# A change to a kernel

A Trainium2 kernel in raw Bass. Each change is traced through the code before it is run; then its result is given, and at the end why.

## The inputs

From the reference program:

~~~python
D_MODEL = 2048
BATCH = 1
SEQ = 256
DEPTH = 2
CHUNK = 64
Q_BLOCK = 128
N_A = DEPTH // 2
N_B = DEPTH - N_A
PLE_DIM = 256
RMS_EPS = 1e-6
NEG_INF = -1e30
SB_HEAD_DIM = 128
SB_HEADS = D_MODEL // SB_HEAD_DIM
SB_WIDTH = SB_HEADS * SB_HEAD_DIM
QK_NOPE_DIM = 128
QK_ROPE_DIM = 64
V_HEAD_DIM = 128
MLA_HEADS = D_MODEL // V_HEAD_DIM
Q_LORA_RANK = D_MODEL // 4
KV_LORA_RANK = D_MODEL // 4
MLA_WIDTH = MLA_HEADS * V_HEAD_DIM
QK_HEAD_DIM = QK_NOPE_DIM + QK_ROPE_DIM
ROPE_THETA = 10000.0
DEPTH_2 = 1
MIX_WIDTH = D_MODEL
ATTN_WIDTH = MIX_WIDTH // 2
CONV_WIDTH = MIX_WIDTH - ATTN_WIDTH
N_HEADS = 8
HEAD_DIM = ATTN_WIDTH // N_HEADS
QK_DIM = HEAD_DIM // 2
CONV_K = 3
D_FF = ((8 * D_MODEL + 3 * 256 - 1) // (3 * 256)) * 256
N_BUCKETS = 32
MAX_DISTANCE = 128
NORM_EPS = 1e-6
SUBLN_EPS = 1e-5
IN_COLS = 3 * ATTN_WIDTH + 3 * CONV_WIDTH
_drawn_inputs = setup_inputs
def setup_inputs(seed=0):
    out = dict(first_inputs(seed))
    for name, value in second_inputs(seed + 1).items():
        if name != "x":
            out[name + "_2"] = value
    return out
def setup_inputs(seed=0):
    import zlib
    import numpy as np
    out = dict(_drawn_inputs(seed))
    spreads = {}
    factors = {'lambda_q2_2': 8.0,
     'lambda_k2_2': 8.0,
     'subln_gain_2': 31.068,
     'conv_norm_gain_2': 22.538,
     'norm_ffn_post_2': 2.675,
     'lambda_q1_2': 64.0,
     'lambda_k1_2': 8.0}
    for name, (base, spread) in spreads.items():
        noise = np.random.default_rng([zlib.crc32(name.encode()), seed]).standard_normal(out[name].shape)
        drawn = base * np.exp(spread * noise) if base else spread * noise
        out[name] = __import__('jax').numpy.asarray(drawn.astype(out[name].dtype))
    for name, factor in factors.items():
        out[name] = (out[name] * factor).astype(out[name].dtype)
    return out
~~~

## The kernel

This version passes the check below. Parts that the changes do not touch are left out, as marked.

~~~python
import itertools
import math
from collections import deque
from contextlib import ExitStack
from dataclasses import dataclass, field
import numpy as np
import concourse.bass as bass
from concourse import mybir
F32 = mybir.dt.float32
F32R = mybir.dt.float32r
BF16 = mybir.dt.bfloat16
ALU = mybir.AluOpType
ACT = mybir.ActivationFunctionType
AX = mybir.AxisListType
P = 128
S = 256
D = 2048
KD = D // P
# ... lines 19 to 27 left out
CONST = ["ident", "flip", "tri", "ones", "perm", "mask", "cos", "sin", "negones"]
# ... lines 29 to 34 left out
APART = (("mixpost", 7),)
XPARTS = ((0, 2), (2, 4), (4, 8), (8, 12), (12, 16))
QBLOCKS = ((0, P), (P, 384))
class Signals:
    def __init__(self):
        self.count, self.when, self.final = {}, {}, False
    def begin(self, final):
        self.count, self.final = {}, final
    def ev(self, sem, *names, by=1):
        n = self.count.get(sem, 0) + by
        self.count[sem] = n
        for name in names:
            self.when[name] = (sem, n)
        return sem, by
    def now(self, sem):
        return sem, self.count.get(sem, 0)
    def at(self, *name):
        return self.when[name] if self.final else None
# ... lines 53 to 55 left out
    def wait_ge(self, *tokens):
        for token in tokens:
            if token is not None and self.seen.get(token[0], 0) < token[1]:
                self.seen[token[0]] = token[1]
                self.e.wait_ge(*token)
# ... lines 61 to 66 left out
class Group:
# ... lines 68 to 75 left out
    per: int = 2
    natural: bool = False
    view: object = None
    scale: float = 1.0
    norm: str = ""
    silu: bool = False
    tmp: bool = False
    tmp0: int = 0
# ... lines 84 to 89 stand in the diff
    k0: int = 0
    war: tuple = ()
    fed: int = 0
    banks: list = field(default_factory=list)
# ... lines 94 to 96 left out
    def pairs(self):
        return (self.nt + 1) // 2
    def width(self, p):
        return min(2, self.nt - 2 * p)
class Plan:
# ... lines 102 to 104 left out
        self.groups, self.chunks = {}, []
        self.bank = {}
        self.ring = 0
        self.split = self.split_lo = 0
    def put(self, kind, *args, makes=()):
        self.steps.append((kind, *args))
        self.made.update(makes)
# ... lines 112 to 128 left out
        while name not in self.made:
# ... lines 130 to 145 left out
    def begin(self, g, banks=None):
        nb = 2 if g.natural else (g.nt + 1) // 2 * (1 if g.one else 2)
        g.banks = banks or self.take(nb)
        g.bank_war = {b: self.bank.get(b) for b in g.banks}
        if g.name in self.groups:
            raise ValueError(f"two groups named {g.name}")
        self.groups[g.name] = g
    def feed(self, g):
        ci = g.fed
        ks = g.kts[ci:ci + (1 if ci < g.ones else g.per)]
        g.fed += len(ks)
        w = g.nt * P
        if g.view:
            parts = [p for j, k in enumerate(ks) for p in g.view(j, k)]
        else:
            parts = [(0, len(ks) * w, g.src[ks[0] * P:(ks[-1] + 1) * P, g.c0:g.c0 + w]
                      .rearrange("(c p) n -> p c n", p=P))]
        i = len(self.chunks)
        self.chunks.append((parts, len(ks) * w))
        g.chunks.append(i)
        self.splits(i + AHEAD - 1)
        for k in ks:
            self.need((*g.x, k))
        self.put("chunk", i, g.name, ci, ks, 0)
        self.turn(self.bg)
        self.put("chunk", i, g.name, ci, ks, 1)
        self.turn(self.fg)
        self.turn(self.bg)
    def rest(self, g):
        while g.fed < len(g.kts):
            self.feed(g)
    def dense(self, g, banks=None):
# ... lines 178 to 180 left out
        kind = "nat" if g.natural else "tmp" if g.tmp else "evict"
# ... lines 182 to 186 left out
def build(nc, a, cst, onehot, gains, lams, out):
    ctx = ExitStack()
    with ctx:
# ... lines 190 to 202 left out
        SL = [R1 + 32768 + 18432 * s for s in range(2)]
# ... lines 204 to 208 left out
        T = at_("T", [P, KD, S], F32, SL[0])
# ... lines 210 to 239 left out
        C, off = {}, 0
# ... lines 241 to 249 left out
        SQ = sb("SQ", [P, 2, S])
        ACC = sb("ACC", [P, 2, S])
# ... lines 252 to 257 left out
        SM = sb("SM", [P, 16])
        TMPG = [sb(f"TMPG{i}", [P, 2, S]) for i in range(2)]
        if pos[0] > 229344:
            raise ValueError(f"SBUF over by {pos[0] - 229344}")
        ps = ctx.enter_context(nc.psum_tensor("ps", [P, 8, 512], F32))
# ... lines 263 to 265 left out
        dense_done, turned, summed_sq, attended = sem("dense_done"), sem("turned"), sem("summed_sq"), sem("attended")
        hi_ready, copied, x_high, squared, act_att = (sem(n) for n in ("hi_ready", "copied", "x_high", "squared",
                                                                      "act_att"))
        lo_ready, evicted, x_low, added, dve_att, small = (sem(n) for n in ("lo_ready", "evicted", "x_low", "added",
# ... lines 270 to 276 left out
        ev, at, now = sig.ev, sig.at, sig.now
        def gain(name, c, n=1):
            return GAIN[:, GCOL[name] + c:GCOL[name] + c + n]
# ... lines 280 to 287 left out
        def goal(g, p):
            if g.tmp:
                return TMPG[g.tmp0 + p][:, :, :]
            dst = g.dst[:, 2 * p:2 * p + g.width(p), :]
# ... lines 292 to 297 stand in the diff
                  "mixpost": 7, "ffnpre": 7}
        NDIM = {"ckv": 512, "cq": 512, "conv": 1024}
        def ordered(total):
            pl = Plan()
            pl.total = total
            K16 = list(range(KD))
            def task(*units):
                return deque(u if isinstance(u, tuple) else (None, u) for u in units)
            def do(kind, *args, makes=(), frees=(), bank=()):
                def unit():
                    pl.put(kind, *args, *[pl.bank.get(b) for b in bank], makes=makes)
                    for b, name in frees:
                        pl.bank[b] = name
                return unit
            def both(*units):
                def unit():
                    for u in units:
                        u()
                return unit
            def xfetch(c):
                return do("xfetch", c, makes=[("xcopy", c)], bank=[4 + c // 2 % 2],
                          frees=[(4 + c // 2 % 2, ("xcopy", c))])
            def xgain(c):
                return do("xgain", c, makes=[("h0", c), ("h0", c + 1)])
            def square(norm, i):
                return do("square", norm, i, makes=[("sq", norm, i)])
            def addsq(norm, i):
                return do("addsq", norm, i)
            def rstd(norm, cols=False, b=6):
                units = [do("ones", norm, b, bank=[b], frees=[(b, ("rs", norm))]), do("rstd", norm, b,
                                                                                      makes=[("rs", norm)])]
# ... lines 329 to 342 stand in the diff
            pl.fg.append(task(*units))
            setup = [(("sqx",), None), None, both(*rstd("pre0")), None, None, None, rcols("pre0"),
                     do("gain1", bank=[7], frees=[(7, ("gain1",))]), do("consts"),
                     do("biasrow", bank=[6], frees=[(6, ("biasrow",))], makes=[("bv",)]),
                     do("lam_dot"), None,
                     do("lam_all", bank=[7], frees=[(7, ("lam",))], makes=[("lam",)]),
                     do("ptiles", 0, bank=[7], frees=[(7, ("ptr", 0))], makes=[("p", 0)])]
# ... lines 350 to 364 left out
            for j in range(4):
# ... lines 366 to 373 left out
                head(f"q{j}", 512 * j, qT[s], war, scale=P ** -0.5, norm=norm, late=not j,
                     ones=0 if j else 2)
# ... lines 376 to 378 left out
                if j == 0:
                    pl.put("late_scale", "q0", "pre0", False)
                    pl.put("late_scale", "k0", "pre0", False)
                pl.bg.append(att_a(2 * j))
                pl.bg.append(att_a(2 * j + 1))
                head(f"g{j}", 3 * D + 512 * j, gT[s], war, norm="pre0", silu=True)
                pl.made.add(("g", "A", j))
# ... lines 386 to 392 stand in the diff
                        pl.dense(g)
                    elif n_ == 0:
                        pl.begin(g)
                        pl.begin(gs[1])
                        for _ in range(2):
                            pl.feed(g)
                            pl.feed(g)
                            pl.feed(gs[1])
                    if norm == "mixpost" and n_ < 2:
                        pl.rest(g)
                    pl.evict(g)
                    for i in range(t0 // 2, (t0 + nt) // 2):
# ... lines 405 to 411 stand in the diff
                    u = [do("res", norm, c, n, war)]
                    if n_:
                        c0, n0 = RESB[n_ - 1]
                        u.append(do("res_low", norm, c0, n0, makes=[(*made, c0 + q) for q in range(n0)]))
                    units.append(both(*u))
                units.append(do("res_low", norm, KD - 2, 2, makes=[(*made, KD - 2), (*made, KD - 1)]))
                return units
            def tail(l, w_out, xs, x, wpp, wpg, nextnorm):
                norm = f"post{l}"
                outproj(f"out{l}_", w_out, K16, xs, x, T, norm)
# ... lines 422 to 436 left out
                units = residual(norm, pl.o_read, ("xs", l))
# ... lines 438 to 466 left out
            wait_next = (("next", 0, 3, 1), None)
            pl.bg.append(task(wait_next, None, both(*rstd("kv")), None, None, None, rcols("kv")))
            pl.fg.append(task(*[do("hb", c, pl.xs_read, makes=[("hb", c), ("hb", c + 1)]) for c in range(0, KD, 2)]))
            def latent(name, src, xs, x, war):
# ... lines 471 to 480 left out
                units = [None, None, both(*rstd(name)), None]
# ... lines 482 to 588 left out
            pl.fg.append(task(do("conv", 1, 0), do("conv", 1, 1, makes=[("conv", 1, 1)]), both(*rstd("conv", b=7)),
                              *[both(*([do("cnorm", c, pl.xs_read)] if c < 8 else []),
                                     *([do("cnorm_low", c - 2, makes=[("o2", 6 + c), ("o2", 7 + c)])] if c else []))
                                for c in range(0, 10, 2)]))
# ... lines 593 to 598 stand in the diff
            wg, wu, wdn = a["w_gate_2"][0], a["w_up_2"][0], a["w_down_2"][0]
            acts_war = pl.last_chunk()
            def up(f, f0):
# ... lines 602 to 605 left out
                pl.fg.append(task(ups[0], both(ups[1], low[0]), low[1]))
# ... lines 607 to 648 left out
            units = []
# ... lines 650 to 665 left out
        steps, groups, chunks = plan.steps, plan.groups, plan.chunks
# ... lines 667 to 670 left out
        def sq_source(norm, i):
            if norm == "pre0":
                return tiles(xT, 2 * i), ("xcopy", 2 * i)
            if norm in ("post0", "post1", "mixpost"):
                out_ = {"post0": "out0_", "post1": "out1_", "mixpost": "out2_"}[norm]
                n_, t0 = next((n_, t0) for n_, (t0, nt) in enumerate(blocks_of(norm)) if t0 <= 2 * i < t0 + nt)
# ... lines 677 to 685 left out
            return tiles(xT, 2 * i), ("xres", "mixpost", max(2 * i, 1))
        def slot_of(kind, p):
            return (p // 2) % 2, 2 * (p % 2)
        def rope_tiles(which):
            return [KR[:, :]] if which == "kr" else [qR[which % 2][:, i, :] for i in range(2)]
        def tensor_engine(e):
# ... lines 692 to 697 stand in the diff
            def chunk(i, name, ci, ks, part):
                g = groups[name]
                n = len(ks) * g.nt * P
                hi = WH[:, i % NSPL, 0:n].rearrange("p (c n) -> p c n", c=len(ks))
                lo = WL[:, i % NSPL, 0:n].rearrange("p (c n) -> p c n", c=len(ks))
                first, last = ci == 0, i == g.chunks[-1]
                pe.wait_ge(at("lo", i))
                if g.natural:
                    b = g.banks[0]
# ... lines 707 to 719 left out
                    if part:
                        m.then_inc(*ev(dense_done, ("used", i), *([("full", name, 0)] if last else [])))
                    return
                js, ts_ = range(len(ks)), range(g.nt)
                slow = not last and (g.slow or not first)
                order = list(itertools.product(js, ts_)) if slow else [(j, t) for t in ts_ for j in js]
                for j, t in order[part * len(order) // 2:(part + 1) * len(order) // 2]:
                    b, k = g.banks[t // 2 if g.one else t], ks[j]
                    if first and j == 0 and g.bank_war[b]:
                        pe.wait_ge(at(*g.bank_war[b]))
                    pe.wait_ge(at(*g.x, k))
# ... lines 731 to 737 stand in the diff
                        m = mm(o, wl, g.xs[:, k, 0:S])
                    else:
# ... lines 740 to 747 stand in the diff
                for j in range(nb):
                    vc = (vi + j) * P
                    mm(ps[:, 6 + j, P:S], Vn[slot][:, 1, vc:vc + P], F1[:, j, S:384], True)
                    m = mm(ps[:, 6 + j, 0:S], Vn[slot][:, 0, vc:vc + P], F1[:, j, 0:S])
                m.then_inc(*ev(attended, ("pv", kind, p)))
            def turn(j):
                tr(ps[:, 6 + j, 0:P], F2[:, j, 0:P])
                tr(ps[:, 6 + j, P:S], F2[:, j, P:S])
                return tr(ps[:, 6 + j, S:384], F2[:, j, S:384])
# ... lines 757 to 762 stand in the diff
                elif kind == "xfetch":
                    c, war = args
                    b = 4 + c // 2 % 2
                    part = next(m for m, (c0, c1) in enumerate(XPARTS) if c0 <= c < c1)
                    pe.wait_ge(at("in", f"x{part}"), at(*war) if war else None)
                    for j in range(2):
                        for t in range(2):
                            m = tr(ps[:, b, j * S + t * P:j * S + (t + 1) * P], XN[:, t, (c + j) * P:(c + j + 1) * P])
                    m.then_inc(*ev(turned, ("xt", c)))
                elif kind == "ones":
                    norm, b, war = args
                    i = LASTSQ[norm]
                    apart = (norm, i) in APART
                    pe.wait_ge(at(*war) if war else None, at("in", "cst"), at("acc", norm, i - apart))
                    if not apart:
                        pe.wait_ge(at("folded", norm))
                        mm(ps[:, b, 0:S], C["ones"], ACC[:, 0, :], True).then_inc(*ev(summed_sq, ("ones", norm)))
# ... lines 780 to 788 stand in the diff
                    rs = normed(norm)
                    tr(ps[:, 7, 0:P], rs[:, 0:P])
                    tr(ps[:, 7, P:S], rs[:, P:S]).then_inc(*ev(turned, ("trc", norm)))
                elif kind == "gain1":
                    pe.wait_ge(at(*args[0]), at("in", "gain1"))
                    tr(ps[:, 7, 0:NROW2], GN[0:NROW2, 1, :]).then_inc(*ev(turned, ("tgain1",)))
                elif kind == "biasrow":
                    pe.wait_ge(at(*args[0]), at("in", "oh"), at("in", "rb"), at("in", "mr"))
                    mm(ps[0:8, 6, 0:384], RB[:, :], OH[:, :], True)
                    mm(ps[0:8, 6, 0:384], C["ones"][0:1, 0:8], MR[:, :]).then_inc(*ev(turned, ("tbias",)))
                elif kind == "lam_all":
                    pe.wait_ge(at(*args[0]), at("lamv",))
                    mm(ps[:, 7, 0:3], C["ones"][0:1, :], LS[:, 4:7], True).then_inc(*ev(turned, ("tlam",)))
# ... lines 802 to 860 left out
                elif kind == "c_scores":
# ... lines 862 to 869 left out
                    m.then_inc(*ev(attended, ("scores", "C", hd)))
                elif kind == "c_turn":
                    hd, = args
                    pe.wait_ge(at("probs", "C", hd))
                    turn(0).then_inc(*ev(attended, ("turned", "C", hd)))
                elif kind == "c_pv":
                    hd, = args
                    pe.wait_ge(at("weights", "C", hd), at("ready", f"vc{hd // 4}", 0))
                    pv("C", hd // 4, hd % 4, 1, hd)
                elif kind == "c_ones":
                    hd, = args
                    pe.wait_ge(at("csq", hd))
                    mm(ps[:, 7, 0:S], C["ones"], F2[:, 0, 0:S], True).then_inc(*ev(attended, ("cones", hd)))
# ... lines 883 to 888 left out
                elif kind == "rows":
                    m_, w6, w7 = args
                    pe.wait_ge(at(*w6), at(*w7), at("xres", "mixpost", KD - 2))
# ... lines 892 to 895 left out
        def scalar_engine(e):
            ac = Waits(e)
            table = [0]
            def act(o, i, f, **kw):
                need = 1 if f in (ACT.Exp, ACT.Ln) else 2 if f in (ACT.Silu, ACT.Sigmoid) else table[0]
                if need == 1 and table[0] != 1:
                    e.preload_act_table_set("natural_log_exp_and_others")
                table[0] = need
                return e.activation(o, i, f, **kw)
# ... lines 905 to 908 left out
            sq_free, acc_free = [None], [None]
            def softmax_exp(b0, n, scale, p, kind):
                for j in range(n):
                    for q, (c0, c1) in enumerate(QBLOCKS):
                        cc = 2 * q + j
                        m = e.activation(F2[:, j, c0:c1], ps[:, b0 + j, c0:c1], ACT.Exp, bias=SM[:, 4 + cc:5 + cc],
                                         scale=scale, accum_out=SM[:, 8 + cc:9 + cc])
                m.then_inc(*ev(act_att, ("exps", kind, p)))
            for kind, *args in steps:
                if kind == "split_hi":
                    i, = args
                    n = chunks[i][1]
                    ac.wait_ge(at("raw", i), at("used", i - NSPL) if i >= NSPL else None)
# ... lines 922 to 927 stand in the diff
                        ac.wait_ge(at("full", g.name, p))
                        for name in g.war:
                            ac.wait_ge(at(*name, g.tmp0 + p) if g.tmp else at(*name))
                        if g.one:
                            act(dst, ps[:, b, :].rearrange("p (a b) -> p a b", a=2), ACT.Copy).then_inc(
                                *ev(copied, ("free", g.name, p), ("ready", g.name, p)))
                            continue
                        act(dst, ps[:, b:b + n, S:2 * S], ACT.Copy).then_inc(*ev(copied, ("half", g.name, p)))
# ... lines 936 to 940 left out
                elif kind == "nat":
                    g = groups[args[0]]
                    b = g.banks[0]
                    ac.wait_ge(at("full", g.name, 0), *[at(*name) for name in g.war])
# ... lines 945 to 950 left out
                    m.then_inc(*ev(copied, ("free", g.name, 0), ("ready", g.name, 0)))
                elif kind == "xfetch" and args[0] >= 4:
                    c = args[0]
                    ac.wait_ge(at("xt", c))
                    act(tiles(xT, c), ps[:, 4 + c // 2 % 2, :].rearrange("p (j s) -> p j s", j=2), ACT.Copy).then_inc(
                        *ev(x_high, ("xcopy", c)))
                elif kind == "xgain":
                    c, = args
                    ac.wait_ge(at("xcopy", c), at("gain0",))
# ... lines 960 to 965 stand in the diff
                    dst = SQ if i else ACC
                    ac.wait_ge(at(*ready), at(*sq_free[0]) if i and sq_free[0] else None,
                               at(*acc_free[0]) if not i and acc_free[0] else None)
                    act(dst[:, :, :], src, ACT.Square).then_inc(
                        *ev(squared, ("sq", norm, i), *([("acc", norm, 0)] if not i else [])))
                    if i:
                        sq_free[0] = ("acc", norm, i)
                elif kind == "rstd":
# ... lines 974 to 976 left out
                    ac.wait_ge(at("ones", norm), at("eps",))
                    act(RW, ps[:, b, 0:S], ACT.Ln, scale=1.0 / NDIM.get(norm, D), bias=EPS[:, :]).then_inc(
                        *ev(squared, ("ln", norm)))
                    ac.wait_ge(now(squared))
                    act(rs[:, :], RW, ACT.Exp, scale=-0.5).then_inc(*ev(squared, ("rs0", norm)))
# ... lines 982 to 988 left out
                elif kind == "lam_dot":
                    ac.wait_ge(at("lamdot",))
                    act(LS[:, 2:4], LS[:, 0:2], ACT.Exp).then_inc(*ev(squared, ("lamexp",)))
                elif kind == "ptiles":
                    l = args[0]
                    ac.wait_ge(at("ptr", l), at(*args[1]) if l else None)
                    act(CQ[:, 0:2, 0:S], TMP[0][:, :, :], ACT.Copy).then_inc(*ev(x_high, ("xhi", "p", l)))
                elif kind == "a_exp":
# ... lines 997 to 1001 left out
                    act(F1[:, :, :], F1[:, :, :], ACT.Exp, scale=-1.0).then_inc(*ev(act_att))
# ... lines 1003 to 1008 left out
                elif kind == "gated":
# ... lines 1010 to 1012 left out
                    act(OB[:, 2 * p:2 * p + 2, 0:S], TMP[p % 2][:, :, :], ACT.Copy).then_inc(
# ... lines 1014 to 1019 left out
                elif kind == "b_turn":
                    p, = args
                    ac.wait_ge(at("turned", "B", p), at("pv", "B", p - 1) if p else at("pv", "A", 7))
                    act(F1[:, :, :], ps[:, 6:8, 0:384], ACT.Copy).then_inc(*ev(act_att, ("weights", "B", p)))
                elif kind == "c_soft":
                    hd, = args
                    exp_table()
                    ac.wait_ge(at("negmax", "C", hd), at("cdone", hd - 1) if hd else at("turned", "B", 7))
                    softmax_exp(6, 2, 1.0, hd, "C")
                elif kind == "c_turn":
                    hd, = args
                    ac.wait_ge(at("turned", "C", hd), at("cdone", hd - 1) if hd else at("pv", "B", 7))
                    act(F1[:, 0, :], ps[:, 6, 0:384], ACT.Copy).then_inc(*ev(act_att, ("weights", "C", hd)))
                elif kind == "c_pv":
                    hd, = args
                    pv_ = backwards(halves(ps[:, 6, 0:S]))
                    ac.wait_ge(at("pv", "C", hd))
                    act(halves(F2[:, 0, 0:S]), pv_, ACT.Square).then_inc(*ev(act_att, ("csq", hd)))
                    act(halves(F2[:, 1, 0:S]), pv_, ACT.Copy).then_inc(*ev(act_att, ("ccopy", hd)))
                elif kind == "c_rstd":
# ... lines 1040 to 1042 left out
                    act(F1[:, 1, 0:S], F1[:, 0, 0:S], ACT.Ln).then_inc(*ev(act_att))
                    ac.wait_ge(now(act_att))
                    act(F2[:, 0, 0:S], F1[:, 1, 0:S], ACT.Exp, scale=-0.5).then_inc(*ev(act_att, ("crs0", hd)))
                elif kind == "c_norm":
# ... lines 1047 to 1052 stand in the diff
                    for c in (2 * i, 2 * i + 1):
                        m = act(T[:, c, :], T[:, c, :], ACT.Copy, scale=gain(norm, c))
                    m.then_inc(*ev(x_high, ("tgain", norm, i)))
                elif kind == "res":
# ... lines 1057 to 1059 left out
                    if norm == "mixpost":
# ... lines 1061 to 1064 left out
                    m.then_inc(*ev(x_high, ("xhi", norm, c)))
                elif kind == "sigm":
                    l, m_ = args
                    for n_ in range(2):
                        ac.wait_ge(at("sum", f"pg{l}_{m_}", n_))
# ... lines 1070 to 1072 left out
                elif kind == "next":
# ... lines 1074 to 1078 left out
                    act(H[:, c + 1, 0:S], xT[:, c + 1, :], ACT.Copy, scale=gain(name, c + 1)).then_inc(
# ... lines 1080 to 1082 left out
                    ac.wait_ge(at(*(sq_free[0] if i else acc_free[0])))
                    act(dst[:, :, :], tiles(xT, c), ACT.Square).then_inc(
# ... lines 1085 to 1087 left out
                elif kind == "hb":
# ... lines 1089 to 1091 left out
                    act(O[:, c + 1, 0:S], xT[:, c + 1, :], ACT.Copy, scale=gain("pre1", c + 1)).then_inc(
                        *ev(x_high, ("xhi", "hb", c)))
                elif kind == "lat_high":
# ... lines 1095 to 1097 left out
                    act(dst[:, c:c + 2, 0:S], TMP[c // 2][:, :, :], ACT.Copy).then_inc(*ev(x_high, ("xhi", name, c)))
                elif kind == "cnorm":
                    c, war = args
                    ac.wait_ge(at("cn", c), at(*war))
                    act(O[:, 8 + c:10 + c, 0:S], TMP[c // 2 % 2][:, :, :], ACT.Copy).then_inc(
                        *ev(x_high, ("xhi", "cn", c)))
                elif kind == "conv":
# ... lines 1105 to 1107 left out
                    ac.wait_ge(at(*ready), at(*(sq_free[0] if i else acc_free[0])))
                    act((SQ if i else ACC)[:, :, :], src, ACT.Square).then_inc(
# ... lines 1110 to 1112 left out
                elif kind == "up":
# ... lines 1114 to 1116 left out
                    act(ACTS[:, k:k + 2, 0:S], TMPG[n_][:, :, :], ACT.Copy).then_inc(*ev(x_high, ("xhi", "up", f, n_)))
                elif kind == "rows_out":
                    m_, = args
                    ac.wait_ge(at("trow", m_), at("used", plan.h3_read))
                    act(XNAT[:, :, 512 * m_:512 * m_ + 512], ps[:, 6:8, :], ACT.Copy).then_inc(
                        *ev(copied, ("rowed", m_)))
                elif kind == "down":
# ... lines 1124 to 1126 left out
                    for t in range(2):
                        ac.wait_ge(at("dsum", m_, t), now(squared))
                        act(TMP[t].ap().rearrange("p a b -> p (a b)"), T2[:, t, 512 * m_:512 * m_ + 512], ACT.Square,
                            accum_out=SM[:, 4 * t + m_:4 * t + m_ + 1]).then_inc(*ev(squared, ("dsq", m_, t)))
                elif kind == "last_norm":
                    ac.wait_ge(at("rowsum",))
                    act(SM[:, 12:14], SM[:, 8:10], ACT.Ln, scale=1.0 / D, bias=EPS[:, :]).then_inc(*ev(squared))
                    ac.wait_ge(now(squared))
                    act(RC[:, :], SM[:, 12:14], ACT.Exp, scale=-0.5).then_inc(*ev(squared, ("rs0", "ffnpost")))
        def scalar_loads(e):
            e.dma_start(GN[:, 0, :], gains[0:P, :]).then_inc(*ev(landed["gain0"], ("in", "gain0"), by=16))
        def vector_engine(e):
# ... lines 1139 to 1147 left out
            def newton(o, v, w, done):
                stt(w, o, -0.5, o, ALU.mult, ALU.mult).then_inc(*ev(small))
                dv.wait_ge(now(small))
                tt(w, w, v, ALU.mult).then_inc(*ev(small))
                dv.wait_ge(now(small))
                stt(o, w, 1.5, o, ALU.add, ALU.mult).then_inc(*ev(small, done))
# ... lines 1154 to 1158 left out
            def sum_squares(norm, i):
                tt(ACC[:, :, :], ACC[:, :, :], SQ[:, :, :], ALU.add).then_inc(*ev(added, ("acc", norm, i)))
                if i == LASTSQ[norm] and (norm, i) not in APART:
                    dv.wait_ge(now(added))
                    tt(ACC[:, 0, :], ACC[:, 0, :], ACC[:, 1, :], ALU.add).then_inc(*ev(added, ("folded", norm)))
            def softmax_max(b0, n, scale, p, kind):
# ... lines 1165 to 1167 left out
                dv.wait_ge(now(dve_att))
                ts(SM[:, 4:8], SM[:, 0:4], -scale, ALU.mult).then_inc(*ev(dve_att, ("negmax", kind, p)))
            def softmax_sum(p, kind):
# ... lines 1171 to 1176 stand in the diff
                    i, = args
                    n = chunks[i][1]
                    dv.wait_ge(at("hi", i))
                    tt(WL[:, i % NSPL, 0:n], RAW[:, i % NRAW, 0:n], WH[:, i % NSPL, 0:n].bitcast(F32),
# ... lines 1181 to 1187 stand in the diff
                        b, n = g.banks[2 * p], g.width(p)
                        dst = goal(g, p)
                        dsts.append(dst)
                        names = [("sum", g.name, p), ("free", g.name, p)]
# ... lines 1192 to 1195 left out
                    if g.norm:
                        dv.wait_ge(at("rs", g.norm))
                        for p, dst in enumerate(dsts):
                            dv.wait_ge(at("sum", g.name, p))
                            stt(dst, dst, g.scale, bc(RSX[:, :]), ALU.mult, ALU.mult).then_inc(
# ... lines 1201 to 1203 left out
                elif kind == "late_scale":
                    g, norm, silu = groups[args[0]], args[1], args[2]
                    dv.wait_ge(at("rs", norm))
                    for p in range(g.pairs):
                        dst = TMPG[g.tmp0 + p][:, :, :] if g.tmp else g.dst[:, 2 * p:2 * p + 2, :]
                        dv.wait_ge(at("sum", g.name, p))
                        stt(dst, dst, g.scale, bc(RSX[:, :]), ALU.mult, ALU.mult).then_inc(
                            *ev(evicted, ("scaled", g.name, p), *([] if silu else [("ready", g.name, p)])))
                elif kind == "gain0":
                    dv.wait_ge(at("tgain0",))
                    e.tensor_copy(GAIN[:, 0:P], ps[:, 7, 0:P]).then_inc(*ev(small, ("gain0",)))
# ... lines 1215 to 1225 left out
                elif kind == "addsq":
                    norm, i = args
                    dv.wait_ge(at("sq", norm, i), at("acc", norm, i - 1))
# ... lines 1229 to 1237 left out
                elif kind == "rcols":
                    norm = args[0]
                    dv.wait_ge(at("trc", norm))
                    e.tensor_copy(RC[:, :], ps[:, 7, 0:S:P]).then_inc(*ev(small, ("rc", norm)))
                elif kind == "gain1":
                    dv.wait_ge(at("tgain1",))
                    e.tensor_copy(GAIN[:, P:P + NROW2], ps[:, 7, 0:NROW2]).then_inc(*ev(small, ("gain1",)))
                    dv.wait_ge(now(small))
                    ts(gain("sub", 0), gain("sub", 0), 0.8, ALU.mult).then_inc(*ev(small, ("subgain",)))
                elif kind == "consts":
# ... lines 1248 to 1250 left out
                    e.tensor_copy(negb[1][:, :], NG[:, 1, :]).then_inc(*ev(small, ("consts",)))
                elif kind == "biasrow":
                    dv.wait_ge(at("tbias",))
                    e.tensor_copy(BV[:, :], ps[0:8, 6, 0:384]).then_inc(*ev(small, ("biasrow",)))
                elif kind == "lam_dot":
                    dv.wait_ge(at("in", "lm"))
                    tt(LP[:, :, :], LM[:, 0:4:2, :], LM[:, 1:4:2, :], ALU.mult).then_inc(*ev(small))
                    dv.wait_ge(now(small))
                    e.tensor_reduce(LS[:, 0:2], LP[:, :, :], AX.X, ALU.add).then_inc(*ev(small, ("lamdot",)))
                    dv.wait_ge(at("lamexp",))
                    tt(LS[:, 4:5], LS[:, 3:4], LS[:, 2:3], ALU.subtract).then_inc(*ev(small))
                    dv.wait_ge(now(small))
                    ts(LS[:, 4:5], LS[:, 4:5], -(0.8 - 0.6 * math.exp(0.0)), ALU.add).then_inc(*ev(small))
                    dv.wait_ge(now(small))
                    stt(LS[:, 7:8], LS[:, 4:5], -1.0, LS[:, 4:5], ALU.mult, ALU.max).then_inc(*ev(small))
                    dv.wait_ge(now(small))
                    ts(LS[:, 7:8], LS[:, 7:8], 1.0, ALU.max).then_inc(*ev(small))
                    dv.wait_ge(now(small))
                    e.reciprocal(LS[:, 5:6], LS[:, 7:8]).then_inc(*ev(small))
                    dv.wait_ge(now(small))
                    tt(LS[:, 4:5], LS[:, 4:5], LS[:, 5:6], ALU.mult)
                    stt(LS[:, 6:7], LS[:, 5:6], 1e-5, LS[:, 5:6], ALU.mult, ALU.mult).then_inc(*ev(small, ("lamv",)))
                elif kind == "lam_all":
                    dv.wait_ge(at("tlam",))
                    e.tensor_copy(NLAM[:, :], ps[:, 7, 0:3]).then_inc(*ev(small, ("lam",)))
# ... lines 1276 to 1283 left out
                elif kind == "a_soft":
# ... lines 1285 to 1289 left out
                    tt(F2[:, :, S:384], F2[:, :, S:384], bc(C["mask"]), ALU.mult).then_inc(
# ... lines 1291 to 1321 left out
                elif kind == "c_bias":
                    hd, = args
                    dv.wait_ge(at("scores", "C", hd), at("in", "rt"))
# ... lines 1325 to 1329 left out
                elif kind == "c_prob":
# ... lines 1331 to 1343 left out
                    m.then_inc(*ev(dve_att, ("probs", "C", hd)))
# ... lines 1345 to 1352 left out
                elif kind == "c_norm":
                    hd = args[0]
                    av, sq, vv, ww = F2[:, 1, 0:S], F2[:, 0, 0:S], F1[:, 0, 0:S], F1[:, 1, 0:S]
# ... lines 1356 to 1358 left out
                    stt(av, av, gain("sub", 0), sq, ALU.mult, ALU.mult).then_inc(*ev(dve_att, ("cgain", hd)))
                elif kind == "c_low":
                    hd = args[0]
                    av = F2[:, 1, 0:S]
                    dv.wait_ge(at("xhi", "C", hd), at("cgain", hd))
                    tt(O[:, hd, S:2 * S], av, O[:, hd, 0:S].bitcast(F32), ALU.subtract).then_inc(
                        *ev(x_low, ("o2", hd), ("cdone", hd)))
                elif kind == "res":
                    norm, c, n, _ = args
                    tm = TMP[c // 2 % 2][:, c % 2:c % 2 + n, :]
                    dv.wait_ge(at("rs", norm), at("tgain", norm, c // 2),
                               at("xres", norm, c - 4 if c > 4 else 1) if c >= 4 else now(x_low))
                    tt(tm, T[:, c:c + n, :], bc(RS[:, :], n), ALU.mult).then_inc(*ev(x_low))
                    dv.wait_ge(now(x_low))
                    tt(xT[:, c:c + n, :], xT[:, c:c + n, :], tm, ALU.add).then_inc(*ev(x_low, ("xres", norm, c)))
                elif kind == "res_low":
# ... lines 1375 to 1379 left out
                    else:
                        l = int(norm == "post1")
                        tt(dst[:, c:c + n, S:2 * S], xT[:, c:c + n, :], dst[:, c:c + n, 0:S].bitcast(F32),
                           ALU.subtract).then_inc(*ev(x_low, *[("xs", l, c + q) for q in range(n)]))
                elif kind == "gupd":
                    l, m_ = args
                    for n_ in range(2):
                        c = 4 * m_ + 2 * n_
                        dv.wait_ge(at("sigm", l, m_, n_), at("ready", f"pp{l}_{m_}", n_))
                        tt(tiles(T, c), tiles(T, c), tiles(PP, c), ALU.mult).then_inc(*ev(added))
                    dv.wait_ge(now(added))
                    for n_ in range(2):
                        c = 4 * m_ + 2 * n_
                        tt(tiles(xT, c), tiles(xT, c), tiles(T, c), ALU.add).then_inc(
                            *ev(added, ("xnew", l, c), ("gupd", l, m_, n_)))
                elif kind == "next":
# ... lines 1396 to 1401 left out
                    if i:
                        dv.wait_ge(at("sq", name, i), at("acc", name, i - 1))
# ... lines 1404 to 1425 left out
                elif kind == "rope":
                    which, = args
                    xs = rope_tiles(which)
# ... lines 1429 to 1592 left out
        def _(e):
            tensor_engine(e)
        @block.vector
        def _(e):
            vector_engine(e)
        @block.scalar
        def _(e):
# ... lines 1600 to 1602 left out
        def _(e):
            gpsimd_engine(e)
        @block.sync
        def _(e):
# ... lines 1607 to 1609 left out
def constants():
# ... lines 1611 to 1628 left out
    cst = np.concatenate([t[n].astype(f) for n in CONST + ["negA", "negB"]], axis=1)
# ... lines 1630 to 1639 left out
def kernel(**inputs):
# ... lines 1641 to 1648 left out
    cst, oh = constants()
    arrays["cst"], arrays["oh"] = cst, oh
    c_ap = nc.dram_tensor("cst", cst.shape, F32, kind="ExternalInput").ap()
# ... lines 1652 to 1664 left out
~~~

## The check

Each version is built for the chip and then run in the instruction-level simulator with its race detector on. The run must end, and the outputs must be finite and agree with the reference within bounds. A version can fail by a data race, a semaphore race, a deadlock, NaN or inf, wrong values, a read of memory that it has not written, or a refusal by the build. The simulator fills memory that was never written with NaN and refuses most reads of bytes that still belong to an earlier tile. The race detector takes semaphore waits and drains, with what follows from them, as order. Queue order serves between TensorE's matmuls and transposes, except in the row-tile case below; on another engine it does not order a compute instruction's write after an earlier compute instruction's read, whatever the distance. It also counts as data races, when nothing orders them, two engines on one PSUM bank and 32-partition quadrant, reads included; two matmuls from different row tiles of one tiling mode into one bank and quadrant; and two Pool instructions in which different Q7 cores both read or both write the same 16 partitions, the cores being counted from each operand's start partition. A wait on an engine's compute instruction covers its earlier compute instructions. Most reads of SBUF or PSUM bytes last written under another tensor's name are refused, padding included.

## Change 1, to the kernel above

~~~diff
--- before.py
+++ after.py
@@ -84,6 +84,7 @@
     one: bool = False
     back: bool = False
     lead: bool = False
+    solo: bool = False
     slow: bool = False
     late: bool = False
     ones: int = 0
@@ -292,6 +293,9 @@
             return backwards(dst) if g.back else dst
         def blocks_of(norm):
             return OUTB2 if norm == "mixpost" else OUTB
+        def apart_block(norm):
+            i = LASTSQ[norm]
+            return next(f"out2_{n_}" for n_, (t0, _) in enumerate(blocks_of(norm)) if t0 == 2 * i)
         def tiles(t, c):
             return t[:, c:c + 2, :]
         LASTSQ = {"pre0": 7, "post0": 7, "kv": 7, "ckv": 1, "cq": 1, "post1": 7, "mixpre": 7, "conv": 3,
@@ -329,14 +333,18 @@
                 return units
             def rcols(norm):
                 return do("rcols", norm, bank=[7], frees=[(7, ("rc", norm))], makes=[("rc", norm)])
+            pl.put("idle", 2, "first")
             do("gain0", bank=[7], frees=[(7, ("gain0",))])()
+            pl.put("idle", 3, "first")
             xfetch(0)()
+            pl.put("idle", 2, "first")
             xfetch(2)()
+            pl.put("idle", 4, "first")
             xgain(0)()
             pl.splits(1)
             xgain(2)()
-            xfetch(4)()
-            units = [both(xfetch(c + 2), xgain(c)) if c + 2 < KD else xgain(c) for c in range(4, KD, 2)]
+            units = [xfetch(4)]
+            units += [both(xfetch(c + 2), xgain(c)) if c + 2 < KD else xgain(c) for c in range(4, KD, 2)]
             units += [square("pre0", 0)]
             units += [both(square("pre0", i), addsq("pre0", i)) for i in range(1, 7)]
             units += [both(square("pre0", 7), addsq("pre0", 7), do("mark", makes=[("sqx",)]))]
@@ -386,7 +394,7 @@
             pl.h_read = pl.last_chunk()
             def outproj(name, src, kts, xs, x, dst, norm):
                 gs = [Group(f"{name}{n_}", src, P * t0, nt, kts, xs, x, per=8 // nt, dst=dst[:, t0:t0 + nt, :],
-                            lead=n_ == 1) for n_, (t0, nt) in enumerate(blocks_of(norm))]
+                            lead=n_ == 1, solo=(norm, t0 // 2) in APART) for n_, (t0, nt) in enumerate(blocks_of(norm))]
                 for n_, (t0, nt) in enumerate(blocks_of(norm)):
                     g = gs[n_]
                     if norm != "mixpost" or n_ > 1:
@@ -405,7 +413,8 @@
                         pl.put("square", norm, i)
                         if i and (norm, i) not in APART:
                             pl.put("addsq", norm, i)
-                        pl.put("tgain", norm, i)
+                        if (norm, i) not in APART:
+                            pl.put("tgain", norm, i)
             def residual(norm, war, made):
                 units = []
                 for n_, (c, n) in enumerate(RESB):
@@ -593,6 +602,7 @@
             outproj("out2_", a["w_out_2"][0], K16, O, ("o2",), T, "mixpost")
             pl.drain(pl.bg)
             both(*rstd("mixpost"))()
+            pl.put("tgain", "mixpost", 7)
             units = residual("mixpost", pl.h2_read, ("h3",))
             both(*units[0:3])()
             pl.fg.append(task(*units[3:]))
@@ -692,6 +702,10 @@
             pe = Waits(e)
             def mm(o, l, r, start=False):
                 return e.matmul(o, l, r, start=start, stop=True, skip_group_check=True)
+            def idle(n, when):
+                l, r = (TMPG[1][:, 0, 0:P], TMPG[1][:, 1, 0:P]) if when == "first" else (C["ones"], C["cos"][:, 0:P])
+                for _ in range(n):
+                    mm(ps[:, 6, S:384], l, r, True)
             def tr(o, i):
                 idn = C["ident"] if i.shape[0] == P else C["ident"][0:i.shape[0], 0:i.shape[0]]
                 return e.transpose(o, i, idn)
@@ -731,7 +745,12 @@
                     if first and g.lead and j == 0 and t == 0:
                         mm(ps[:, b, 0:S], C["ones"], C["cos"], True)
                     wh, wl = hi[:, j, t * P:(t + 1) * P], lo[:, j, t * P:(t + 1) * P]
-                    if g.one:
+                    if g.solo:
+                        o = ps[:, b, 0:S]
+                        mm(o, wh, g.xs[:, k, 0:S], first and j == 0)
+                        mm(o, wh, g.xs[:, k, S:2 * S])
+                        m = mm(o, wl, g.xs[:, k, 0:S])
+                    elif g.one:
                         o = ps[:, b, t % 2 * S:(t % 2 + 1) * S]
                         mm(o, wh, g.xs[:, k, 0:S], first and j == 0 and t % 2 == 0)
                         mm(o, wh, g.xs[:, k, S:2 * S])
@@ -740,8 +759,8 @@
                         mm(ps[:, b, :], wh, g.xs[:, k, :], first and j == 0)
                         m = mm(ps[:, b, S:2 * S], wl, g.xs[:, k, 0:S])
                     end = j == js[-1] and t == g.nt - 1
-                    whole = last and j == js[-1] and (t % 2 == 1 or end)
-                    names = ([("full", name, t // 2)] if whole else []) + ([("used", i)] if end else [])
+                    whole = last and j == js[-1] and (g.solo or t % 2 == 1 or end)
+                    names = ([("full", name, t if g.solo else t // 2)] if whole else []) + ([("used", i)] if end else [])
                     if names:
                         m.then_inc(*ev(dense_done, *names))
             def pv(kind, slot, vi, nb, p):
@@ -757,6 +776,11 @@
             for kind, *args in steps:
                 if kind == "chunk":
                     chunk(*args)
+                elif kind == "idle":
+                    n, when = args
+                    if when == "first":
+                        pe.wait_ge(at("zeros",))
+                    idle(n, when)
                 elif kind == "gain0":
                     pe.wait_ge(at("in", "ident"), at("in", "gain0"))
                     tr(ps[:, 7, 0:P], GN[:, 0, :]).then_inc(*ev(turned, ("tgain0",)))
@@ -780,9 +804,12 @@
                     else:
                         mm(ps[:, b, 0:S], C["ones"], ACC[:, 0, :], True)
                         mm(ps[:, b, 0:S], C["ones"], ACC[:, 1, :])
+                        pe.wait_ge(at("sqhalf", norm))
+                        mm(ps[:, b, 0:S], C["ones"], SQ[:, 0, :])
+                        idle(2, norm)
                         pe.wait_ge(at("sq", norm, i))
-                        mm(ps[:, b, 0:S], C["ones"], SQ[:, 0, :])
                         mm(ps[:, b, 0:S], C["ones"], SQ[:, 1, :]).then_inc(*ev(summed_sq, ("ones", norm)))
+                        idle(16, norm)
                 elif kind == "rcols":
                     norm, war = args
                     pe.wait_ge(at(*war) if war else None, at("rs", norm))
@@ -922,6 +949,8 @@
                     act(WH[:, i % NSPL, 0:n], RAW[:, i % NRAW, 0:n], ACT.Copy).then_inc(*ev(hi_ready, ("hi", i)))
                 elif kind in ("evict", "tmp"):
                     g = groups[args[0]]
+                    if g.solo:
+                        continue
                     for p in range(g.pairs):
                         b, n = g.banks[p if g.one else 2 * p], g.width(p)
                         dst = goal(g, p)
@@ -960,6 +989,13 @@
                     act(H[:, c, 0:S], xT[:, c, :], ACT.Copy, scale=gain("pre0", c))
                     act(H[:, c + 1, 0:S], xT[:, c + 1, :], ACT.Copy, scale=gain("pre0", c + 1)).then_inc(
                         *ev(x_high, ("xhi", "h0", c)))
+                elif kind == "square" and (args[0], args[1]) in APART:
+                    norm, i = args
+                    g = groups[apart_block(norm)]
+                    ac.wait_ge(at("full", g.name, 0), at(*sq_free[0]))
+                    act(SQ[:, 0, :], ps[:, g.banks[0], 0:S], ACT.Square).then_inc(*ev(squared, ("sqhalf", norm)))
+                    ac.wait_ge(at("full", g.name, 1))
+                    act(SQ[:, 1, :], ps[:, g.banks[1], 0:S], ACT.Square).then_inc(*ev(squared, ("sq", norm, i)))
                 elif kind == "square":
                     norm, i = args
                     src, ready = sq_source(norm, i)
@@ -1047,6 +1083,12 @@
                     hd = args[0]
                     ac.wait_ge(at("cgain", hd), at(*args[1]))
                     act(O[:, hd, 0:S], F2[:, 1, 0:S], ACT.Copy).then_inc(*ev(x_high, ("xhi", "C", hd)))
+                elif kind == "tgain" and (args[0], args[1]) in APART:
+                    norm, i = args
+                    g = groups[apart_block(norm)]
+                    for t, c in enumerate((2 * i, 2 * i + 1)):
+                        m = act(T[:, c, :], ps[:, g.banks[t], 0:S], ACT.Copy, scale=gain(norm, c))
+                    m.then_inc(*ev(x_high, ("tgain", norm, i), ("free", g.name, 0)))
                 elif kind == "tgain":
                     norm, i = args
                     ac.wait_ge(at("sq", norm, i))
@@ -1171,6 +1213,7 @@
                 dv.wait_ge(at("exps", kind, p))
                 e.reciprocal(SM[:, 12:16], SM[:, 8:12]).then_inc(*ev(dve_att))
                 dv.wait_ge(now(dve_att))
+            e.memset(TMPG[1][:, :, :], 0.0).then_inc(*ev(small, ("zeros",)))
             e.memset(EPS[:, :], 1e-6).then_inc(*ev(small, ("eps",)))
             for kind, *args in steps:
                 if kind == "split_lo":
@@ -1181,7 +1224,7 @@
                        ALU.subtract).then_inc(*ev(lo_ready, ("lo", i)))
                 elif kind in ("evict", "tmp"):
                     g = groups[args[0]]
-                    if g.one:
+                    if g.one or g.solo:
                         continue
                     dsts = []
                     for p in range(g.pairs):
~~~

### Trace

1. The diff, hunk by hunk.
- Group: new field `solo`.
- `apart_block(norm)`: names the out2 block whose first tile is 2*LASTSQ, that is 14 for mixpost.
- Start of the plan: `idle` steps of 2, 3, 2 and 4 matmuls; `xfetch(4)` moves from an immediate step to the first fg unit.
- outproj: `solo` is set where `(norm, t0 // 2)` is in APART, so mixpost with t0 = 14. `tgain` for pair 7 leaves this loop and is put after `rstd("mixpost")`.
- TensorE: `idle(n, when)` writes `ps[:, 6, S:384]`, bank 6 columns 256 to 383, with start=True. Solo chunks accumulate one tile per bank in columns 0:256. "full" is signalled per tile.
- "ones", apart branch: wait on `sqhalf`, a matmul of SQ half 0, `idle(2)`, wait on `sq`, a matmul of SQ half 1 that signals, then `idle(16)`.
- ScalarE: evict skips solo groups; `square` and `tgain` for (mixpost, 7) read the group's PSUM banks.
- VectorE: memset of `TMPG[1]` to 0 signalling `zeros`; evict skips solo groups.

2. Start-up idles. Are the operands written before they are read? `e.memset(TMPG[1][:, :, :], 0.0)` signals `("zeros",)` on `small`, and TensorE does `pe.wait_ge(at("zeros",))` for "first". The memset covers both 128-column slices. The first later writer of `TMPG[1]` is a tmp eviction, which waits on `("full", ...)` from a later TensorE instruction; a wait on an engine's compute instruction covers its earlier compute instructions, so the reads are ordered before that write. Closed.

3. Bank 6 at the start. The first printed user of bank 6 is the "ones" step of pre0, on TensorE as well, in columns 0:256 with start=True on its first matmul. Between TensorE's matmuls queue order serves, the row-tile case apart, and these all use all 128 partitions. No other engine touches bank 6 before that matmul among the printed steps, which use banks 4, 5 and 7 for xfetch and gain0. Closed.

4. `xfetch(4)`. Does anything need xcopy 4 before it is emitted? The units run `xfetch(4)`, then `both(xfetch(6), xgain(4))`, then `both(xfetch(8), xgain(6))`. Each xgain(c) follows xfetch(c). The bank is 4 + 4//2 % 2 = 4, whose guard is read when the unit runs, through `pl.bank.get(b)`. Order is kept. The body of the scheduler is left out.

5. Solo accumulation. With t0 = 14 and nt = 2 and `one` false, `begin` takes (2+1)//2*2 = 2 banks. Tile 0 uses banks[0], tile 1 banks[1]; `first and j == 0` starts each bank once, for the first k. Per k the three products hi*hi, hi*lo and lo*hi add into columns 0:256. The old form kept hi*hi in 0:256 and the two cross products in 256:512 and summed at eviction; the result is the same sum. `full` for t = 0 and t = 1 fires at the last j of the last chunk. For that chunk `slow` is false, so the order is t-major and tile 0 finishes before tile 1. That is sound.

6. Readers of those banks. The apart `square` waits `("full", name, 0)`, then `("full", name, 1)`, and reads banks[0], banks[1]. `tgain` runs later on the same engine, after both waits, and signals `("free", g.name, 0)` for later users of the banks. VectorE no longer touches them. `SQ` is guarded by `at(*sq_free[0])`. ScalarE reading PSUM and writing SBUF is legal. The residual at c = 14 waits `("tgain", norm, 7)`, which is put before `residual`. Nothing is missing here.

7. Which bank does the mixpost "ones" use? `def rstd(norm, cols=False, b=6)` and the call is `both(*rstd("mixpost"))()`, so b = 6. That is the bank `idle` writes. Does `idle(2, norm)` disturb the open sum? The order on TensorE is:
   - `mm(ps[:, 6, 0:S], ones, ACC0, True)`: bits cleared, then set for columns 0:256;
   - ACC1 and SQ0: added;
   - idle twice: `mm(ps[:, 6, 256:384], ..., True)`;
   - SQ1 with start=False into columns 0:256.
   
   The Trainium skill's PSUM page says a first_mm matmul clears the has_written bits of the whole 2 KiB bank in the quadrants it writes, not only its own columns. All four quadrants are written. So columns 0:256 have clear bits when SQ1 arrives, and it overwrites. The sum of squares keeps only tile 15's share, about 1/16 of the total, and the reciprocal root comes out near 4 times too large. The mixpost normalisation would be finite but wrong.

8. Does `idle(16, norm)` meet a reader? The increment `("ones", norm)` sits on the SQ1 matmul, before the 16 idles. ScalarE then does `ac.wait_ge(at("ones", norm), at("eps",))` and `act(RW, ps[:, b, 0:S], ACT.Ln, ...)` (the unpacking of b is left out, but the step is put with norm and b = 6, and the Ln must read what "ones" wrote). Sixteen TensorE writes to bank 6 follow with no semaphore. ScalarE's wait covers only instructions up to SQ1, and TensorE waits for nothing before the idles. So a ScalarE read of bank 6, columns 0:256, all quadrants, is unordered with TensorE writes to bank 6, columns 256:384. Disjoint columns do not help: the PSUM page of the Trainium skill gives a collision per bank and quadrant whatever the columns, and the check counts it as a data race.

9. Could timing or another line separate them? The sixteen matmuls are issued right behind SQ1, and the Ln needs only SQ1's completion. No drain or wait stands between them. The pair overlaps, and even if it did not, no order exists. The two idles before SQ1 are safe from this: they precede the increment, so Ln comes after them.

10. Weighing. Two faults are certain by the lines: the cleared accumulation in step 7, seen only when outputs are compared, and the bank conflict in step 8, seen by the race detector while the run is still in the mixpost norm. The race is met first. The forecast is a data race on PSUM bank 6 between the trailing idle matmuls and the Ln read, with wrong values behind it.

Verdict before the run: it fails with a data race (chance of passing: 3 in 100).

### Result

The version failed with a data race.

~~~text
PsumBankConflict: PSUM bank conflict (core 0): Activation READ(ps) and the earlier PE WRITE(ps) both use PSUM bank 6, partitions 0-31, and nothing orders them: the earlier instruction is PE instruction #7878 and engine Activation is only synchronized with PE instructions through #7868.
Prior Instruction I-8828 :  PE Matmult out=[dt.float32@ps_set+3328:[[4096, 128], [1, 128]]] in=[dt.float32@CS_92_set+768:[[1408, 128], [1, 128]], dt.float32@CS_92_set+384:[[1408, 128], [1, 128]]] start_tensor_calc=True stop_tensor_calc=True tile_size=(128, 128) tile_position=(0, 0) 
Current Instruction I-18935 : ACT Activation wait:S[summed_sq]>=9 out=[dt.float32@SQ_101_set+256:[[512, 128], [1, 256]]] in=[dt.float32@ps_set+3072:[[4096, 128], [1, 256]], dt.float32@EPS_98_set:[[1, 128], [1, 1]], 0.00048828125, 0] func=ActivationFunctionType.Ln  update:S[squared]++1
~~~

## Trying a fix

Step 8's fault: the PE write at +3328 is an `idle(16, norm)` matmul (#7878, synchronised only through #7868), the Activation read at +3072 the Ln; both use bank 6. These idles need another bank, which cures step 7 too; bank 7's earlier readers precede `("o2", k)`.

~~~diff
--- before.py
+++ after.py
@@ -705,6 +705,7 @@
             def idle(n, when):
                 l, r = (TMPG[1][:, 0, 0:P], TMPG[1][:, 1, 0:P]) if when == "first" else (C["ones"], C["cos"][:, 0:P])
+                b = 6 if when == "first" else 7
                 for _ in range(n):
-                    mm(ps[:, 6, S:384], l, r, True)
+                    mm(ps[:, b, S:384], l, r, True)
             def tr(o, i):
                 idn = C["ident"] if i.shape[0] == P else C["ident"][0:i.shape[0], 0:i.shape[0]]
~~~

The mixpost idles leave bank 6, so the Ln read meets no later TensorE write and the open sum keeps its written bits. Bank 7's printed readers, the heads' and the conv norm, precede the `o2` tiles on which the out2 chunks wait; later TensorE users of bank 7 follow in queue order. Start-up idles stay in bank 6, away from the gain0 copy. The risk is a bank 7 reader in a left-out line, or a fault hidden after this norm. Chance of passing: 87 in 100.

The patched version passed the check.

The pass confirms that, with the late idles in bank 7, the detector finds no unordered pair and the values agree; it was not run on a chip. The patch cures the race and takes step 7's clearing out of the open sum, though no run showed that fault alone. It keeps all 2 and 16 late idles and adds no wait. That bank 7's earlier readers precede `("o2", k)` is partly a guess at left-out lines. The try's list of bank 7's printed readers is not whole: VectorE's `gain0`, `gain1`, `rcols` and `lam_all` copies read it earlier, and `rows_out` reads it later, after a wait on `("trow", m_)`.

## Why change 1 failed

The rule is in the check: two engines on one PSUM bank and 32-partition quadrant need an order, whatever the columns. A wait on `("ones", norm)` covers TensorE only up to the matmul that carries the increment. Before the change that matmul was the last of its step, so the step left no TensorE write to its bank behind the increment.

A chip could be hit too, where the two accesses overlap in time: the Trainium skill's PSUM page reports `PSUM_COLLISION` and mostly wrong data for a TensorE write against a ScalarE read, disjoint columns included (this kernel not run on one).

The trace in hindsight. The forecast was right, and step 8 decided it. That step rested on left-out lines for the Ln's b; the message settles it as bank 6. Step 9's "The pair overlaps" is a guess: the message shows only missing order. Step 7's second fault is sound by the PSUM page, but no run showed it, since the race ended the failing one.

To carry over. When filler matmuls are added around a PSUM accumulation, check which bank and quadrants they write: each needs an order with every read of these by another engine. One that follows the signalling matmul is not covered by the read's wait on that matmul and needs an order of its own, such as TensorE waiting for the read or the reading engine waiting on the filler or a later matmul, and one with start=True inside an open sum clears the written-bits of the whole bank in its quadrants.
